# A change to a kernel

A Trainium2 kernel in raw Bass. Each change is traced through the code before it is run; then its result is given, and at the end why.

## The inputs

From the reference program:

~~~python
D_MODEL = 1024
BATCH = 1
SEQ = 1024
DEPTH = 2
DEC_BATCH = 8
DEC_SEQ = 8
PAST_LEN = 256
PAGE_SIZE = 128
N_A_LAYERS = DEPTH // 2
N_B_LAYERS = DEPTH - N_A_LAYERS
D_FF = 4 * D_MODEL
EPS = 1e-6
A_HEADS = 8
A_DK = D_MODEL // A_HEADS
A_DV = D_MODEL // A_HEADS
A_QK_W = A_HEADS * A_DK
A_V_W = A_HEADS * A_DV
A_CONV = 4
A_CHUNK = 64
A_CONV_W = 2 * A_QK_W + A_V_W
A_IN_W = A_CONV_W + A_V_W + 2 * A_HEADS
B_HEADS = 8
B_HD = D_MODEL // (2 * B_HEADS)
B_QK_W = B_HEADS * 2 * B_HD
B_V_W = B_HEADS * 2 * B_HD
ROPE_THETA = 500000.0
ROT_DIM = B_HD // 4
Q_BLOCK = 128
kernel_name = "yoco_gdn_diffattn_step"
~~~

The reference program's inputs, by name, type and shape:

~~~text
x_prompt: float32 [1, 1024, 1024]
x_sample: float32 [8, 8, 1024]
cache_k: float32 [20, 128, 8, 2, 64]
cache_v: float32 [20, 128, 8, 128]
page_table: int32 [8, 2]
state_delta: float32 [1, 8, 8, 128, 128]
state_conv: float32 [1, 8, 3, 3072]
ln_mix: float32 [2, 1024]
ln_mlp: float32 [2, 1024]
w_up: float32 [2, 1024, 4096]
w_down: float32 [2, 4096, 1024]
w_in_a: float32 [1, 1024, 4112]
conv_a: float32 [1, 4, 3072]
a_log: float32 [1, 8]
dt_bias: float32 [1, 8]
o_norm_a: float32 [1, 128]
w_out_a: float32 [1, 1024, 1024]
ln_kv: float32 [1024]
w_kv: float32 [1024, 2048]
k_norm: float32 [64]
w_q_b: float32 [1, 1024, 1024]
q_norm_b: float32 [1, 64]
lam_q1: float32 [1, 64]
lam_k1: float32 [1, 64]
lam_q2: float32 [1, 64]
lam_k2: float32 [1, 64]
subln_b: float32 [1, 128]
w_out_b: float32 [1, 1024, 1024]
~~~

## The kernel

This version passes the check below. Parts that the changes do not touch are left out, as marked.

~~~python
import math
import numpy as np
import concourse.bass as bass
from concourse import mybir
F32 = mybir.dt.float32
F32R = mybir.dt.float32r
BF16 = mybir.dt.bfloat16
I32 = mybir.dt.int32
ALU = mybir.AluOpType
ACT = mybir.ActivationFunctionType
AX = mybir.AxisListType
ds = bass.ds
P = 128
D = 1024
KC = D // P
# ... lines 16 to 20 left out
TP = 3 * GRP
WIDTH = [GRP, GRP, T - 2 * GRP]
H = 8
DH = D // H
FF = 4 * D
EPS = 1e-6
TAPS = 4
CONVW = 3 * D
U = SEQ // P + 1
# ... lines 30 to 55 left out
def rope_tables():
# ... lines 57 to 60 left out
    for m in range(2):
        for half in range(2):
            r = slice(m * B_HD + half * ROT // 2, m * B_HD + (half + 1) * ROT // 2)
            cos[r], sin[r] = np.cos(ang), np.sin(ang) * (2 * half - 1)
# ... lines 65 to 67 left out
        self.sem, self.per = nc.alloc_semaphore(name), per
    def at(self, i, k=None):
        v = i * self.per + (self.per if k is None else k)
        return max(v, 0) if isinstance(v, int) else v
class Slab:
    def __init__(self, n0, per=0, j=0):
# ... lines 74 to 76 left out
        self.half = n0 // 2 + (per // 2) * j
# ... lines 78 to 80 left out
def program(nc, x_prompt, x_sample, cache_k, cache_v, page_table, state_delta, state_conv,
            ln_mix, ln_mlp, w_up, w_down, w_in_a, conv_a, a_log, dt_bias, o_norm_a, w_out_a,
            ln_kv, w_kv, k_norm, w_q_b, q_norm_b, lam_q1, lam_k1, lam_q2, lam_k2, subln_b, w_out_b,
            y_prompt, y_sample, k_prompt, v_prompt, k_sample, v_sample,
# ... lines 85 to 87 left out
    class Region:
        def __init__(self, at):
            self.at = at
        def tensor(self, name, shape, dt=F32):
            size = int(np.prod(shape[1:])) * (2 if dt == BF16 else 4)
            t = nc.alloc_sbuf_tensor_at(name, shape, dt, offset=base + self.at)
            self.at += (size + 31) // 32 * 32
            assert self.at <= top, (name, self.at, top)
            return t
    mem = Region(0)
# ... lines 98 to 101 left out
    RAW = [mem.tensor(f"w_raw{s}", [P, KC, P]) for s in range(2)]
# ... lines 103 to 105 left out
    IDENT = mem.tensor("ident", [P, P])
# ... lines 107 to 111 left out
    work_at = mem.at
# ... lines 113 to 115 left out
    PS = nc.alloc_psum_tensor("ps", [P, 8, 512], F32)
# ... lines 117 to 121 left out
    def load_slab(sp, s, src, wide=False):
        dst = RAW[s.slot][:, :, :]
        if wide:
            dst = dst.rearrange("p (k a) c -> p k (a c)", a=2)
        sp.wait_ge(w_lo.sem, w_lo.at(s.n - 2))
        sp.dma_start(dst, src).then_inc(w_dma[s.slot], 16)
    def scale_slab(pool, s, g):
        pool.wait_ge(w_dma[s.slot], 16 * s.half + 16)
# ... lines 130 to 134 left out
    def hi_slab(act, s):
        act.wait_ge(w_scaled.sem, w_scaled.at(s.n))
        act.wait_ge(w_used.sem, w_used.at(s.n - 2))
        nc.scalar.activation(WH[s.slot][:, :, :], RAW[s.slot][:, :, :], ACT.Copy).then_inc(w_hi.sem, 1)
# ... lines 139 to 142 left out
    def slab_products(s, bank, xh, xl, ks, chunks, cols=None, first=True, last=True):
        for k in ks:
            for t, (w, x) in enumerate(((WH, xh), (WH, xl), (WL, xh))):
                wt = w[s.slot][:, k, :] if cols is None else \
                    w[s.slot][:, :, :].rearrange("p (k a) c -> p k (a c)", a=2)[:, k, cols]
                for g in range(3):
                    mm = nc.tensor.matmul(PS[:, bank + g, 0:WIDTH[g]], wt, x[:, k, g * GRP:g * GRP + WIDTH[g]],
                                          start=(k == 0 and t == 0), stop=(k == chunks - 1 and t == 2))
        return mm
# ... lines 152 to 157 left out
    mem = Region(work_at)
    XIN = [mem.tensor(f"x_in{i}", [P, D]) for i in range(4)]
# ... lines 160 to 167 left out
    SQ0 = mem.tensor("sq_token", [P, D])
    keep = Region(top - 12288)
# ... lines 170 to 185 left out
    t_tr = Steps(nc, "xy_transposed")
    t_hi = Steps(nc, "x_hi_and_y_copied_by_scalar")
    t_lo = Steps(nc, "x_lo_and_y_copied_by_vector")
# ... lines 189 to 198 left out
    def tile_width(t):
        return P if t < SEQ // P else NS
    def start_sync(sp):
        def const(dst, a, name):
            sp.dma_start(dst, nc.inline_tensor(np.ascontiguousarray(a), name).ap()).then_inc(c_in, 16)
        const(IDENT[:, :], np.eye(P, dtype=np.float32), "c_ident")
        xs = x_sample.rearrange("b q d -> (b q) d")
        for t in range(U):
            if t == 4:
# ... lines 208 to 213 left out
                for m in range(2):
                    c = slice(m * B_HD, (m + 1) * B_HD)
# ... lines 216 to 224 left out
            if t >= 4:
                sp.wait_ge(t_tr.sem, t_tr.at(t - 4))
                sp.wait_ge(t_ss.sem, t_ss.at(t - 4))
            w = tile_width(t)
            src = x_prompt[0, t * P:(t + 1) * P, :] if t < U - 1 else xs
            sp.dma_start(XIN[t % 4][0:w, :], src).then_inc(x_in[t % 4], 16)
    def start_tensor(pe):
        pe.wait_ge(c_in, 16 * N_CONST)
        for t in range(U):
            w = tile_width(t)
            pe.wait_ge(x_in[t % 4], 16 * (t // 4 + 1))
            pe.wait_ge(t_lo.sem, t_lo.at(t - 2))
            b = 4 + 2 * (t % 2)
            for k in range(KC):
                mm = nc.tensor.transpose(PS[:, b + k // 4, (k % 4) * P:(k % 4) * P + w],
                                         XIN[t % 4][0:w, k * P:(k + 1) * P], IDENT[0:w, 0:w])
            mm.then_inc(t_tr.sem, 1)
# ... lines 242 to 245 left out
        nc.tensor.transpose(PS[:, 3, 0:44], PROWS[:, :], IDENT[0:44, 0:44]).then_inc(s_tr.sem, 1)
        pe.wait_ge(s_cp.sem, s_cp.at(0))
        nc.tensor.transpose(PS[:, 3, 0:96], CROWS[:, :], IDENT[0:96, 0:96]).then_inc(s_tr.sem, 1)
# ... lines 249 to 251 left out
        pe.wait_ge(t_lo.sem, t_lo.at(U - 1))
        for r in range(24):
            mm = nc.tensor.transpose(PS[:, 4 + r // 12, (r % 12) * 24:(r % 12) * 24 + 24],
                                     SROWS[:, r * P:(r + 1) * P], IDENT[0:24, 0:24])
        mm.then_inc(s_tr.sem, 1)
    def sum_bcast(pe, t):
        pe.wait_ge(t_dg.sem, t_dg.at(t))
        w = tile_width(t)
# ... lines 260 to 263 left out
    def start_scalar(act):
        exp_ln_set()
        for t in range(U):
            w = tile_width(t)
# ... lines 268 to 273 left out
            act.wait_ge(t_tr.sem, t_tr.at(t))
            b = 4 + 2 * (t % 2)
            for half in range(2):
                ins = nc.scalar.activation(XH[:, 4 * half:4 * half + 4, t * P:t * P + w],
                                           PS[:, b + half, :].rearrange("p (k c) -> p k c", k=4)[:, :, 0:w], ACT.Copy)
            ins.then_inc(t_hi.sem, 1)
        act.wait_ge(s_tr.sem, s_tr.at(0))
        nc.scalar.activation(PAR[:, :], PS[:, 3, 0:44], ACT.Copy).then_inc(s_cp.sem, 1)
        act.wait_ge(s_tr.sem, s_tr.at(1))
        nc.scalar.activation(CW[:, :, :, :].rearrange("p a b c -> p (a b c)"), PS[:, 3, 0:96], ACT.Copy).then_inc(s_cp.sem, 1)
# ... lines 284 to 286 left out
        nc.scalar.activation(LAM[:, :], PS[:, 3, 0:2], ACT.Copy).then_inc(s_cp.sem, 1)
        act.wait_ge(s_tr.sem, s_tr.at(2))
        nc.scalar.activation(SCT[:, :, :, :, :].rearrange("p s h b w -> p (s h b w)").rearrange("p (k c) -> p k c", k=2),
                             PS[:, 4:6, 0:288], ACT.Copy).then_inc(s_cp.sem, 1)
    def start_vector(dve):
# ... lines 292 to 298 left out
        for t in range(U):
            w = tile_width(t)
            dve.wait_ge(t_ss.sem, t_ss.at(t))
            dve.wait_ge(t_bc.sem, t_bc.at(t - 2))
            nc.vector.tensor_scalar(DIAG[t % 2][0:w, 0:w], IDENT[0:w, 0:w], SSC[0:w, t:t + 1], None,
                                    ALU.mult).then_inc(t_dg.sem, 1)
            dve.wait_ge(t_hi.sem, t_hi.at(t))
            b = 4 + 2 * (t % 2)
            for half in range(2):
                c = (slice(None), slice(4 * half, 4 * half + 4), slice(t * P, t * P + w))
                ins = nc.vector.tensor_tensor(XL[c], PS[:, b + half, :].rearrange("p (k c) -> p k c", k=4)[:, :, 0:w],
                                              XH[c].bitcast(F32), ALU.subtract)
            ins.then_inc(t_lo.sem, 1)
# ... lines 312 to 320 left out
    mem = Region(work_at)
    RP = [mem.tensor(f"conv_in_prompt{i}", [P, TAPS - 1 + SEQ]) for i in range(2)]
    RS = [mem.tensor(f"conv_in_sample{i}", [P, NB, TAPS - 1 + NQ]) for i in range(2)]
    QKV = [mem.tensor(f"{n}_t", [P, UW]) for n in "qkv"]
# ... lines 325 to 337 left out
    mem.at = a_y + UW * 4
# ... lines 339 to 349 left out
    SB8 = Region(a_lt).tensor("state_sample", [P, NB, P])
    SQ = Region(a_at).tensor("squares", [P, TP])
    WT = Region(a_t).tensor("w_t", [P, U, P])
    DT = Region(a_u).tensor("decay_t", [P, UW])
    DB = Region(a_y).tensor("decay_beta_t", [P, UW])
    UZ = Region(a_y).tensor("u_by_batch", [NS, NB, P])
    RN = Region(a_k).tensor("head_rstd", [P, TP])
    mem = Region(a_lt)
# ... lines 358 to 373 left out
    def gates_sync(sp):
        sp.wait_ge(t_dg.sem, t_dg.at(U - 1))
        sp.wait_ge(s_cp.sem, s_cp.at(3))
        end = 4 * D + 2 * H
# ... lines 378 to 390 left out
    def gates_tensor(pe):
        pe.wait_ge(g_dve.sem, g_dve.at(0))
        pe.wait_ge(t_lo.sem, t_lo.at(U - 1))
# ... lines 394 to 402 left out
        for u in range(U):
            w = tile_width(u)
            mm = nc.tensor.transpose(PS[0:w, u // 3, (u % 3) * P:(u % 3 + 1) * P], BAF[:, u * P:u * P + w],
                                     IDENT[:, :])
# ... lines 407 to 417 left out
    def gates_scalar(act):
        act.wait_ge(g_pool.sem, g_pool.at(0))
        nc.scalar.activation(WBH[:, :, :], WBR[:, :, :], ACT.Copy).then_inc(g_act.sem, 1)
        act.wait_ge(t_bc.sem, t_bc.at(U - 1))
        nc.scalar.activation(RSTD[:, 0:SEQ].rearrange("p (a c) -> p a c", a=2), PS[:, 0:2, :], ACT.Ln,
                             scale=1.0 / D, bias=EPS).then_inc(n_ln.sem, 1)
        nc.scalar.activation(RSTD[:, SEQ:T], PS[:, 2, 0:NS], ACT.Ln, scale=1.0 / D, bias=EPS).then_inc(n_ln.sem, 1)
# ... lines 425 to 537 left out
    def cols(u, n=1):
        return slice(u * P, (u + n) * P)
# ... lines 540 to 543 left out
    def b3(bank, n=3):
        return PS[:, bank, 0:n * P].rearrange("p (u c) -> p u c", u=n)
    def in_slab(g, s):
        return Slab(4 * g + s) if isinstance(g, int) else Slab(4 + s, 4, g - 1)
    def half_rows(v):
        return slice(v * HB, (v + 1) * HB)
    def hcols(x, n=1):
        return slice(x * HB, (x + n) * HB)
# ... lines 552 to 557 left out
    def delta_sync(sp, h, g):
        if g is not None:
            for s in range(3):
                load_slab(sp, in_slab(g, s), w_in_a[0, :, ds(s * D + g * P, P)].rearrange("(k p) c -> p k c", p=P))
# ... lines 562 to 566 left out
        if g is not None:
            load_slab(sp, in_slab(g, 3), w_in_a[0, :, ds(3 * D + g * P, P)].rearrange("(k p) c -> p k c", p=P))
# ... lines 569 to 589 left out
    def delta_pre_tensor(pe, h):
        pe.wait_ge(d_hs.sem, d_hs.at(h))
        for G in range(NG):
            pe.wait_ge(a_ev.sem, a_ev.at(4 * h + 3, G + 1 + G // 2))
            for x in range(3):
                u = 3 * G + x
                mm = nc.tensor.matmul(PS[:, G, cols(x)], HS[:, 2, u:u + 1].to_broadcast([P, P]), IDENT[:, :],
# ... lines 597 to 599 left out
        for G in range(NG):
            if G == 2:
                pe.wait_ge(d_lt.sem, d_lt.at(h, 1))
            for other, bank in ((1, KK_BANK[G]), (0, QK_BANK[G])):
                for x in range(3):
                    c = cols(3 * G + x)
                    mm = nc.tensor.matmul(PS[:, bank, cols(x)], QKV[1][:, c], QKV[other][:, c], start=True, stop=True)
            mm.then_inc(d_kk.sem, 1)
        pe.wait_ge(a_si.sem, a_si.at(4 * h + 2))
        for G in range(NG):
            pe.wait_ge(d_ec.sem, d_ec.at(h, G + 1))
            pe.wait_ge(d_lt.sem, d_lt.at(h, G + 2))
            for x in range(3):
                u = 3 * G + x
                nc.tensor.transpose(PS[:, G, cols(x)], QKV[1][:, cols(u)], IDENT[:, :])
                mm = nc.tensor.transpose(PS[:, VT_BANK[G], cols(x)], QKV[2][:, cols(u)], IDENT[:, :])
# ... lines 616 to 630 left out
    def delta_levels_tensor(pe, h):
        def half(r):
# ... lines 633 to 675 left out
        for r in range(NR):
            half(r)
# ... lines 678 to 680 left out
        for G in range(NG):
# ... lines 682 to 684 left out
            for x in range(3):
                u = 3 * G + x
                mm = nc.tensor.matmul(PS[:, G, cols(x)], KB[:, u, :], UI[:, u, :], start=True, stop=True)
# ... lines 688 to 699 left out
    def scan_o(pe, h, t):
# ... lines 701 to 705 left out
        if t > 0:
            nc.tensor.matmul(PS[:, 4, 0:P], ST[t % 2][:, :], QD[:, cols(t)], start=True, stop=False)
        nc.tensor.matmul(PS[:, 4, 0:P], UU[t % 2][:, :], ATT[:, t, :], start=(t == 0), stop=True).then_inc(d_po.sem, 1)
        nc.tensor.matmul(PS[:, 5, 0:P], KD[:, t, :], UU[t % 2][:, :], start=True, stop=True).then_inc(d_ps.sem, 1)
    def scan_sample_u(pe, h):
        pe.wait_ge(d_uc.sem, d_uc.at(h, U - 1))
        pe.wait_ge(d_si, 16 * h + 16)
        last = U - 1
        nc.tensor.matmul(PS[:, 3, NS:P], VB[:, last, :], UI[:, last, NS:P], start=True, stop=True)
        for b in range(NB):
            nc.tensor.matmul(PS[:, 3, b * NQ:(b + 1) * NQ], SB8[:, b, :], WT[:, last, b * NQ:(b + 1) * NQ],
                             start=(b == 0), stop=False, skip_group_check=True)
        mm = nc.tensor.matmul(PS[:, 3, 0:NS], VB[:, last, :], UI[:, last, 0:NS], start=False, stop=True,
                              skip_group_check=True)
        mm.then_inc(d_pu.sem, 1)
    def scan_sample_o(pe, h):
        last = U - 1
        pe.wait_ge(d_uc.sem, d_uc.at(h, U))
        pe.wait_ge(d_oc.sem, d_oc.at(h, U - 1))
        nc.tensor.transpose(PS[:, 4, 0:P], U8T[:, :], IDENT[:, :]).then_inc(d_pu.sem, 1)
        for b in range(NB):
            nc.tensor.matmul(PS[:, 3, b * NQ:(b + 1) * NQ], SB8[:, b, :],
                             QD[:, last * P + b * NQ:last * P + (b + 1) * NQ],
                             start=(b == 0), stop=False, skip_group_check=True)
        pe.wait_ge(d_uc.sem, d_uc.at(h))
        mm = nc.tensor.matmul(PS[:, 3, 0:NS], U8[:, :], ATT[0:NS, last, 0:NS], start=False, stop=True,
                              skip_group_check=True)
        mm.then_inc(d_po.sem, 1)
    def scan_sample_state(pe, h):
        last = U - 1
        pe.wait_ge(d_uz.sem, d_uz.at(h))
        pe.wait_ge(d_st.sem, d_st.at(h, U - 1))
        for half in range(2):
            mm = nc.tensor.matmul(PS[:, 5 - half, :], KD[0:NS, last, :], UZ[:, 4 * half:4 * half + 4, :],
# ... lines 740 to 747 left out
    def delta_window_tensor(pe, h, g):
        for s in range(4):
# ... lines 750 to 757 left out
            for k in range(KC):
# ... lines 759 to 782 left out
                elif g is not None:
                    mm = slab_products(n, 0, XH, XL, [k], KC)
            if g is not None:
                mm.then_inc(w_used.sem, 1)
    def tail_tensor(pe, h, g):
# ... lines 788 to 792 left out
        for s in range(3):
            mm = nc.tensor.transpose(PS[0:27, 7, cols(s)], TAIL[:, s, :], IDENT[:, :])
        mm.then_inc(a_tp.sem, 1)
    def act_norm(act, sq, pe_s, ln, i, src, scale):
        nc.scalar.activation(SQ[:, :], src, ACT.Square).then_inc(sq.sem, 1)
# ... lines 798 to 812 left out
    def delta_main_scalar(act, h, slab):
        act.wait_ge(d_pu.sem, d_pu.at(h, 0))
        for G in range(NG):
            act.wait_ge(d_df.sem, d_df.at(h, G + 1))
            for x in range(3):
                u = 3 * G + x
                ins = nc.scalar.activation(DB[:, cols(u)], DT[:, cols(u)], ACT.Exp, bias=HS[:, 0, u:u + 1])
            ins.then_inc(d_ex.sem, 1)
            c = slice(G * GW, (G + 1) * GW)
# ... lines 822 to 826 left out
        for G in range(NG):
# ... lines 828 to 830 left out
            nc.scalar.activation(g3(VB, G), b3(VT_BANK[G]), ACT.Copy)
            act.wait_ge(d_sc.sem, d_sc.at(h, G + 1))
            for x in range(3):
                u = 3 * G + x
                ins = nc.scalar.activation(KD[:, u, :], PS[:, G, cols(x)], ACT.Copy, scale=HS[:, 4, u:u + 1])
            ins.then_inc(d_vk.sem, 1)
        for r in range(NR):
# ... lines 838 to 846 left out
            rows = slice(0, P) if L < LV - 1 else half_rows(1)
            nc.scalar.activation(gc(YY, G, n)[rows], PS[rows, G, 0:n * HB], ACT.Copy).then_inc(d_yc.sem, 1)
            if L == LV - 1:
                for v in range(2):
                    q = half_rows(v)
                    ins = nc.scalar.activation(g3(UI, G)[q, :, hcols(v)], UC[q, 3 * G:3 * G + 3, :], ACT.Copy)
                ins.then_inc(d_dc.sem, 1)
        for G in range(NG):
            act.wait_ge(d_pw.sem, d_pw.at(h, G + 1))
            act.wait_ge(d_py.sem, d_py.at(h))
            nc.scalar.activation(g3(WT, G), b3(G), ACT.Copy, scale=-1.0).then_inc(d_wc.sem, 1)
    def u_scalar(act, h, t):
        act.wait_ge(d_pu.sem, d_pu.at(h, t + 1))
        if t < U - 1:
# ... lines 861 to 864 left out
            nc.scalar.activation(UU[t % 2][:, :], PS[:, 3, 0:P], ACT.Copy, scale=HS[:, 1, t:t + 1]).then_inc(d_uc.sem, 1)
        else:
            nc.scalar.activation(U8T[:, :], PS[:, 3, 0:P], ACT.Copy).then_inc(d_uc.sem, 1)
            act.wait_ge(d_pu.sem, d_pu.at(h))
            nc.scalar.activation(U8[:, :], PS[0:NS, 4, 0:P], ACT.Copy, scale=HS[0:NS, 1, t:t + 1]).then_inc(d_uc.sem, 1)
    def o_scalar(act, h, t):
# ... lines 871 to 873 left out
        w = tile_width(t)
        nc.scalar.activation(OR[:, t * P:t * P + w],
                             PS[:, 4 if t < U - 1 else 3, 0:w], ACT.Copy).then_inc(d_oc.sem, 1)
    def delta_window_scalar(act, h, g):
        for s in range(4):
# ... lines 879 to 895 left out
            if s == 3:
# ... lines 897 to 904 left out
                if g is not None:
                    act.wait_ge(a_tp.sem, a_tp.at(g))
                    act.wait_ge(a_to, 32 * g)
                    nc.scalar.activation(TAILT[:, :, :].rearrange("p s c -> p (s c)"), PS[0:27, 7, 0:GW],
                                         ACT.Copy).then_inc(a_tc.sem, 1)
# ... lines 910 to 919 left out
    def delta_main_vector(dve, h, slab):
        dve.wait_ge(d_pu.sem, d_pu.at(h, 0))
        def differences(G):
            dve.wait_ge(d_pg.sem, d_pg.at(h, G + 1))
            for x in range(3):
                u = 3 * G + x
                ins = nc.vector.tensor_scalar(DT[:, cols(u)], PS[:, G, cols(x)], HS[:, 2, u:u + 1], 0.0,
# ... lines 927 to 954 left out
        for r in range(NR):
# ... lines 956 to 961 left out
            elif 4 <= r < 7:
                c = slice((r - 4) * GW, (r - 3) * GW)
# ... lines 964 to 981 left out
    def state_vector(dve, h, t):
# ... lines 983 to 993 left out
        for half in range(2):
            b = slice(4 * half, 4 * half + 4)
            nc.vector.tensor_tensor(SB8[:, b, :], SB8[:, b, :], PS[:, 5 - half, :].rearrange("p (b c) -> p b c", b=4),
                                    ALU.add).then_inc(d_st.sem, 1)
    def conv_tap(dve, h, g, s, w):
# ... lines 999 to 1006 left out
        for out, src in ((QKV[s][:, 0:SEQ], RP[s % 2][:, w:w + SEQ]),
                         (QKV[s][:, SEQ:T].rearrange("p (b q) -> p b q", b=NB), RS[s % 2][:, :, w:w + NQ])):
            if w == 0:
                ins = nc.vector.tensor_scalar(out, src, CWH[:, w, s:s + 1], None, ALU.mult)
            else:
                ins = nc.vector.scalar_tensor_tensor(out, src, CWH[:, w, s:s + 1], out, ALU.mult, ALU.add)
        ins.then_inc(a_cv.sem, 1)
    def evacuate(dve, g, s):
        n = in_slab(g, s).n
        if s == 3:
            dve.wait_ge(o_mu.sem, o_mu.at(g - 1))
            dve.wait_ge(w_used.sem, w_used.at(n))
            for b in range(3):
                c = slice(b * GRP, (b + 1) * GRP)
# ... lines 1021 to 1043 left out
    def qk_normed(dve, g, s):
        dve.wait_ge(q_ln.sem, q_ln.at(2 * g + s))
        src = QKV[s][:, 0:TP]
        nc.vector.scalar_tensor_tensor(src, src, DH ** -0.5 if s == 0 else 1.0, RN[:, :], ALU.mult,
# ... lines 1048 to 1121 left out
    def over_delta_heads(eng, body):
        body(0)
        with eng.Fori(1, H - 1) as h:
# ... lines 1125 to 1157 left out
        delta_window_vector(dve, None, 0)
        def body(h):
            dve.wait_ge(q_mu.sem, q_mu.at(2 * h + 1))
            delta_main_vector(dve, h, in_slab(h + 1, 0))
            delta_window_vector(dve, h, h + 1)
        over_delta_heads(dve, body)
        delta_main_vector(dve, H - 1, Slab(4 * H))
        delta_window_vector(dve, H - 1, None)
    def delta_all_gpsimd(pool):
        pool.wait_ge(s_cp.sem, s_cp.at(0))
        scale_slab(pool, Slab(0), G_MIX0)
        gates_gpsimd(pool)
        delta_window_gpsimd(pool, None, 0)
        def body(h):
            scale_slab(pool, in_slab(h + 1, 0), G_MIX0)
            delta_main_gpsimd(pool, h)
            delta_window_gpsimd(pool, h, h + 1)
        over_delta_heads(pool, body)
        scale_slab(pool, Slab(4 * H), None)
        delta_main_gpsimd(pool, H - 1)
        delta_window_gpsimd(pool, H - 1, None)
    mem = Region(mix_at)
    OL = mem.tensor("mix_lo", [P, H, TP], F32R)
    mem = Region(mix_at)
    HID0 = [mem.tensor(f"hidden0_{n}", [P, 4, TP], F32R) for n in ("hi", "lo")]
    mem = Region(work_at)
    OH = mem.tensor("mix_hi", [P, H, TP], F32R)
    ACC = mem.tensor("acc", [P, KC, TP])
# ... lines 1186 to 1192 stand in the diff
    def flat(ap):
        return ap.rearrange("p a c -> p (a c)")
    def chunk(t, m):
        return t[:, m, :] if isinstance(m, int) else flat(t[:, ds(m, 1), :])
    class Proj:
        def __init__(self, name, nb, w, mix_ready, next_gain):
            self.nb, self.w, self.next_gain = nb, w, next_gain
            self.mix_ready = mix_ready
            self.hi = Steps(nc, name + "_mix_hi")
            self.lo = Steps(nc, name + "_mix_lo")
            self.zero = Steps(nc, name + "_sum_zero")
            self.free = Steps(nc, name + "_out_read")
            self.new = Steps(nc, name + "_x_steps", 4)
            self.sq = Steps(nc, name + "_x_squared")
            self.sums = Steps(nc, name + "_square_sum")
        def slab(self, j, s):
            return Slab(self.nb + 2 * j + s) if isinstance(j, int) else Slab(self.nb + s, 2, j)
        def x_ready(self, eng, k):
            eng.wait_ge(self.new.sem, self.new.at(k))
        def load(self, sp, j, s):
            load_slab(sp, self.slab(j, s), self.w[:, ds(j * 2 * P + s * P, P)].rearrange("(k p) c -> p k c", p=P))
        def first_loads(self, sp):
            self.load(sp, 0, 0)
            self.load(sp, 0, 1)
        def sync(self, sp):
            with sp.Fori(1, KC // 2) as j:
                self.load(sp, j, 0)
                self.load(sp, j, 1)
        def tensor(self, pe):
            def body(j):
                for s in range(2):
                    n = self.slab(j, s)
                    pe.wait_ge(w_lo.sem, w_lo.at(n.n))
                    pe.wait_ge(self.free.sem, self.free.at(2 * j + s - 2))
                    for k in range(KC):
                        if isinstance(j, int) and s == 0:
                            pe.wait_ge(self.lo.sem, self.lo.at(k))
                        mm = slab_products(n, 3 * s, OH, OL, [k], KC)
                    mm.then_inc(w_used.sem, 1)
            body(0)
            with pe.Fori(1, KC // 2) as j:
                body(j)
        def scalar(self, act):
            self.mix_ready(act)
            for k in range(KC):
                nc.scalar.activation(OH[:, k, :], MIX[:, k, :], ACT.Copy).then_inc(self.hi.sem, 1)
# ... lines 1239 to 1247 left out
        def vector(self, dve):
# ... lines 1249 to 1253 left out
            def body(j):
                for s in range(2):
# ... lines 1256 to 1261 left out
                    nc.vector.tensor_tensor(grouped(t), banks(3 * s), grouped(chunk(XH, m).bitcast(F32)),
                                            ALU.add).then_inc(self.free.sem, 1)
                    dve.wait_ge(self.free.sem, self.free.at(m))
# ... lines 1265 to 1267 left out
                    nc.vector.tensor_scalar(chunk(ACC, m), t, 1.0, None, ALU.mult).then_inc(self.new.sem, 1)
# ... lines 1269 to 1286 left out
    class Mlp:
        def __init__(self, name, nb, layer, gain_col, before, next_gain, last):
            self.nb, self.layer, self.gain, self.next_gain, self.last = nb, layer, gain_col, next_gain, last
            self.before = before
            self.half = Steps(nc, name + "_down_half")
            self.free = Steps(nc, name + "_out_read")
# ... lines 1293 to 1301 left out
        def x_ready(self, eng, k):
            eng.wait_ge(self.xl.sem, self.xl.at(k))
        def steps(self, part, j):
            if part == "head":
                order, n, o, u, d, per = [("up", 0, 0)], 0, 0, 0, 0, (0, 0, 0, 0)
            elif part == "loop":
# ... lines 1308 to 1312 left out
            for kind, g, par in order:
                for s in range(4):
                    out.append((kind, g, par, s, Slab(self.nb + n, per[0], j), o + per[1] * j, o % 2,
# ... lines 1316 to 1320 left out
            after = [x[0] for x in out[1:]] + ["next" if part == "tail" else "up"]
            return [(*x, a) for x, a in zip(out, after)]
        def run(self, eng, body):
            def part(name, j):
                for x in self.steps(name, j):
                    body(name, *x)
            part("head", 0)
            with eng.Fori(0, 3) as j:
                part("loop", j)
            part("tail", 0)
# ... lines 1331 to 1336 left out
        def first_loads(self, sp):
            for s in range(2):
                self.load(sp, "up", 0, s, Slab(self.nb + s))
        def sync(self, sp):
            def body(part, kind, g, par, s, n, o, op, u, up, d, after):
                if part != "head" or s >= 2:
                    self.load(sp, kind, g, s, n)
            self.run(sp, body)
        def tensor(self, pe):
            def body(part, kind, g, par, s, n, o, op, u, up, d, after):
                first = part == "head" and s == 0
                pe.wait_ge(w_lo.sem, w_lo.at(n.n))
                if kind == "up":
                    pe.wait_ge(self.free.sem, self.free.at(o - 2))
                    for k in range(KC):
                        if first:
                            self.before.x_ready(pe, k)
                        mm = slab_products(n, 3 * op, XH, XL, [k], KC)
                    mm.then_inc(w_used.sem, 1)
                    if first:
                        pe.wait_ge(self.before.sums.sem, self.before.sums.at(KC - 1))
                        for c in range(3):
                            if c == 2:
                                pe.wait_ge(self.rs.sem, self.rs.at(0, 1))
                            nc.tensor.matmul(PS[:, 6 + c % 2, 0:WIDTH[c]], ONES[:, :], SQA[:, c * GRP:c * GRP + WIDTH[c]],
                                             start=True, stop=True).then_inc(self.ss.sem, 1)
                    return
                if s == 0:
# ... lines 1365 to 1373 stand in the diff
                if after != "next" or not self.last:
                    hi_slab(act, Next(n))
                if part == "head" and s == 0:
                    exp_ln_set()
                    for c in range(3):
                        act.wait_ge(self.ss.sem, self.ss.at(0, c + 1))
                        nc.scalar.activation(RSTD[:, c * GRP:c * GRP + WIDTH[c]], PS[:, 6 + c % 2, 0:WIDTH[c]], ACT.Ln,
                                             scale=1.0 / D, bias=EPS).then_inc(self.rs.sem, 1)
                    act.wait_ge(self.rs.sem, self.rs.at(0, 3))
                    nc.scalar.activation(RSTD[:, 0:T], RSTD[:, 0:T], ACT.Exp, scale=-0.5).then_inc(self.rs.sem, 1)
                if kind == "up":
                    t = TMP[up][:, :]
                    act.wait_ge(self.free.sem, self.free.at(o))
                    nc.scalar.activation(t, t, ACT.Square).then_inc(self.hid.sem, 1)
                    act.wait_ge(self.hid.sem, self.hid.at(u, 1))
                    nc.scalar.activation(HID[par][0][:, s, :], t, ACT.Copy).then_inc(self.hid.sem, 1)
                elif part == "tail" and g == 7 and not self.last:
                    for a in range(2):
                        m = 2 * s + a
                        act.wait_ge(self.free.sem, self.free.at(o + a))
                        nc.scalar.activation(XH[:, m, :], ACC[:, m, :], ACT.Copy).then_inc(self.xh.sem, 1)
                        act.wait_ge(self.sums.sem, self.sums.at(m, 0))
                        nc.scalar.activation(SQT[:, :], ACC[:, m, :], ACT.Square).then_inc(self.sq.sem, 1)
            self.run(act, body)
        def vector(self, dve):
            def body(part, kind, g, par, s, n, o, op, u, up, d, after):
                if after != "next" or not self.last:
                    lo_slab(dve, Next(n))
                if kind == "up":
                    dve.wait_ge(w_used.sem, w_used.at(n.n))
                    if part == "head" and s == 0:
                        dve.wait_ge(self.rs.sem, self.rs.at(0))
                    dve.wait_ge(self.lo.sem, self.lo.at(u - 2))
                    nc.vector.scalar_tensor_tensor(grouped(TMP[up][:, :]), banks(3 * op), 0.0, grouped(RSTD[:, :]),
                                                   ALU.max, ALU.mult).then_inc(self.free.sem, 1)
                    return
                for a in range(2):
                    m = 2 * s + a
                    if a == 0:
                        dve.wait_ge(self.half.sem, self.half.at(d))
                    else:
                        dve.wait_ge(w_used.sem, w_used.at(n.n))
                    if s == 0 and a == 0:
                        dve.wait_ge(self.free.sem, self.free.at(o, 0))
                    nc.vector.tensor_tensor(grouped(ACC[:, m, :]), banks(3 * ((op + a) % 2)), grouped(ACC[:, m, :]),
                                            ALU.add).then_inc(self.free.sem, 1)
                    if part == "tail" and g == 7 and not self.last:
# ... lines 1421 to 1424 left out
                        nc.vector.tensor_tensor(XL[:, m, :], ACC[:, m, :], XH[:, m, :].bitcast(F32), ALU.subtract
                                                ).then_inc(self.xl.sem, 1)
            self.run(dve, body)
        def gpsimd(self, pool):
            def body(part, kind, g, par, s, n, o, op, u, up, d, after):
                if after != "next":
                    scale_slab(pool, Next(n), self.gain if after == "up" else None)
                elif not self.last:
                    scale_slab(pool, Next(n), self.next_gain)
                if kind == "up":
                    pool.wait_ge(self.hid.sem, self.hid.at(u))
                    nc.gpsimd.tensor_tensor(HID[par][1][:, s, :], TMP[up][:, :], HID[par][0][:, s, :].bitcast(F32),
                                            ALU.subtract).then_inc(self.lo.sem, 1)
                elif part == "tail" and g == 7 and not self.last:
# ... lines 1439 to 1457 left out
    mlp1 = Mlp("mlp1", N_MLP1, 1, G_MLP1, proj_b, None, True)
    mem = Region(work_at)
# ... lines 1460 to 1464 left out
    KS = [KS0, KS1]
# ... lines 1466 to 1473 left out
    PT = [mem.tensor(f"probs_t{i}", [P, SEQ // P, P]) for i in range(2)]
# ... lines 1475 to 1491 left out
    PGT = Region(cw_at).tensor("page_numbers", [1, NB * NPG], I32)
    MASKF = Region(ks1_at).tensor("masks_f32", [P, 4 * P + NS])
    KCT = Region(probs1_at).tensor("cache_keys_t", [P, NB * NPG, P])
    VR = MIX[:, H - 1, :]
# ... lines 1496 to 1542 left out
    def att_load(sp, j, a, s):
        src = w_q_b[0] if s == 1 else w_kv
        off = a * P + (D if s == 2 else 0)
        load_slab(sp, att_slab(j, a, s), src[:, ds(j * 2 * P + off, P)].rearrange("(k p) c -> p k c", p=P))
# ... lines 1547 to 1549 left out
    def over_heads(eng, body):
        body(0, 0)
        body(0, 1)
        with eng.Fori(1, H // 2 - 1) as j:
# ... lines 1554 to 1559 left out
    def gcols(g):
        return slice(g * GRP, (g + 1) * GRP)
    def att_sync(sp):
# ... lines 1563 to 1568 left out
        for n, full in enumerate((np.eye(P), np.where(k > q, NEG, 0.0))):
            for part in range(2):
                rows = full[part * B_HD:(part + 1) * B_HD]
                mask[:, (2 * n + part) * P:(2 * n + part + 1) * P] = np.concatenate([rows, rows])
        q, k = (np.arange(P) % NS)[:, None], np.arange(NS)[None, :]
        mask[:, 4 * P:] = np.where((q // NQ == k // NQ) & (k % NQ <= q % NQ), 0.0, NEG)
        for dst, a, name in ((COS[:, :], tables[:, 0], "c_cos"), (SIN[:, :], tables[:, 1], "c_sin"),
# ... lines 1576 to 1578 left out
            sp.dma_start(dst, nc.inline_tensor(np.ascontiguousarray(a.astype(np.float32)), name).ap()).then_inc(b_in, 16)
# ... lines 1580 to 1583 left out
        def key_pages(h, before=None):
            head = ds(h, 1)
            for n in range(NB * NPG):
                src = cache_k[pages[n], :, head, :, :].rearrange("a t b m d -> (a t b) (m d)")
                if n == 0 and before is not None:
                    sp.wait_ge(b_pv.sem, b_pv.at(before, SAMPLE_AT + 1))
                sp.dma_start(CP[:, n, :], src).then_inc(b_kin, 16)
        def swap(a, i):
# ... lines 1592 to 1594 left out
            for m in range(2):
                one, two = (slice(m * B_HD + c * ROT // 2, m * B_HD + (c + 1) * ROT // 2) for c in range(2))
# ... lines 1597 to 1603 left out
        def body(j, a):
            h = 2 * j + a
            last = is_head(j, a, H - 1)
            if not last:
                att_load(sp, j, a + 1, 2)
            head, cols_h = ds(h, 1), ds(h * P, P)
            for n in range(NB * NPG):
                src = cache_v[pages[n], :, head, :].rearrange("a t b d -> (a t b) d")
# ... lines 1612 to 1615 left out
                sp.dma_start(CP[:, n, :], src).then_inc(b_vin, 16)
# ... lines 1617 to 1623 left out
            if last:
# ... lines 1625 to 1637 left out
    def map_rows(m):
        return slice(m * B_HD, (m + 1) * B_HD)
    def unit_products(s, bank, g, ks):
        for k in ks:
            for t, (w, x) in enumerate(((WH, XH), (WH, XL), (WL, XH))):
                mm = nc.tensor.matmul(PS[:, bank, 0:WIDTH[g]], w[s.slot][:, k, :], x[:, k, g * GRP:g * GRP + WIDTH[g]],
                                      start=(k == 0 and t == 0), stop=(k == KC - 1 and t == 2))
        return mm
    def kq_sum(pe, h, s, g, bank):
        i = 2 * h + s
        pe.wait_ge(b_sq.sem, b_sq.at(i, g + 1))
        nc.tensor.matmul(PS[:, bank, 0:GRP], BO64[:, :], SQB[:, (3 * s + g) % 2, :],
# ... lines 1650 to 1656 left out
    def scores(pe, h, a, i):
        K, Q = KS[a]
        d = slice((i % 4) * P, (i % 4 + 1) * P)
# ... lines 1660 to 1674 left out
        for part in range(2):
            for m in range(2):
                mm = nc.tensor.matmul(PS[:, score_bank(i, m) + i // 4, d], IDH[map_rows(m), part, :],
                                      MDH[map_rows(m), part, :], start=False, stop=part == 1)
                if part == 1:
                    mm.then_inc(b_s.sem, 1)
    def probs_transpose(pe, h, i):
# ... lines 1682 to 1686 left out
        for t in range(i + 1):
            mm = nc.tensor.transpose(PS[:, 4 + t // 4, (t % 4) * P:(t % 4 + 1) * P], PB[i % 2][:, 0, t * P:(t + 1) * P],
                                     IDENT[:, :])
# ... lines 1690 to 1710 left out
    def out_sum(pe, h, p):
        pe.wait_ge(b_oc.sem, b_oc.at(h, 2 * p + 2))
        i = out_tile(p)
        w = tile_width(i)
        mm = nc.tensor.matmul(PS[:, 6, SUMS:SUMS + w], ONES[:, :], SQO[p % 2][:, 0:w], start=True, stop=i == NT)
        if i < NT:
            mm = nc.tensor.matmul(PS[:, 6, SUMS:SUMS + w], SC[:, i, 3, 0:1].to_broadcast([P, P]), IDENT[:, :],
                                  start=False, stop=True)
        mm.then_inc(b_os.sem, 1)
    def att_first_head_tensor(pe):
        for s in range(3):
            n = att_slab(0, 0, s)
            pe.wait_ge(w_lo.sem, w_lo.at(n.n))
            if s == 1:
                pe.wait_ge(mlp0.free.sem, mlp0.free.at(95))
            if s == 2:
                pe.wait_ge(b_ev.sem, b_ev.at(0, 3))
            for k in range(KC):
# ... lines 1729 to 1740 left out
                mm = slab_products(n, 3 * (s % 2), XH, XL, [k], KC)
# ... lines 1742 to 1749 left out
    def att_tensor(pe):
        pe.wait_ge(mlp0.free.sem, mlp0.free.at(94))
        att_first_head_tensor(pe)
        def body(j, a):
            h = 2 * j + a
            first, last = is_head(j, a, 0), is_head(j, a, H - 1)
            K = KS[a][0]
            def cache_keys(r):
# ... lines 1758 to 1762 left out
                for x in range(4):
                    mm = nc.tensor.transpose(PS[:, 4 + r % 2, x * P:(x + 1) * P], CP[:, 4 * r + x, :], IDENT[:, :])
# ... lines 1765 to 1774 left out
            for g in range(3):
                for x in range(3):
                    u = 3 * g + x
                    w = tile_width(u)
                    mm = nc.tensor.transpose(PS[0:w, g, x * P:(x + 1) * P], K[:, u * P:u * P + w], IDENT[:, :])
# ... lines 1780 to 1785 left out
            for g, bank in enumerate((3, 7, 5)):
                if bank == 5:
                    pe.wait_ge(b_pc.sem, b_pc.at(h))
                for x in range(3):
                    u = 3 * g + x
                    w = tile_width(u)
                    mm = nc.tensor.transpose(PS[0:w, bank, x * P:(x + 1) * P], VR[:, u * P:u * P + w], IDENT[:, :])
# ... lines 1793 to 1813 left out
            if last:
# ... lines 1815 to 1908 left out
    def att_ln(act, h, s, g, bank):
# ... lines 1910 to 1913 left out
        nc.scalar.activation(RNB[:, gcols(g)], PS[:, bank, 0:GRP], ACT.Ln, scale=1.0 / B_HD, bias=EPS
# ... lines 1915 to 1920 left out
    def att_out(act, h, p):
        w = tile_width(out_tile(p))
# ... lines 1923 to 1925 left out
        nc.scalar.activation(OTB[p % 2][:, 0:w], PS[:, 6, 0:w], ACT.Copy).then_inc(b_oc.sem, 1)
        nc.scalar.activation(SQO[p % 2][:, 0:w], PS[:, 6, 0:w], ACT.Square).then_inc(b_oc.sem, 1)
    def att_out_rstd(act, h, p):
        w = tile_width(out_tile(p))
# ... lines 1930 to 1935 left out
    def att_scalar(act):
        exp_ln_set()
        hi_slab(act, att_slab(0, 0, 1))
        for c in range(3):
            act.wait_ge(b_sum.sem, b_sum.at(0, c + 1))
            nc.scalar.activation(RSTD[:, c * GRP:c * GRP + WIDTH[c]], PS[:, 6 + c % 2, 0:WIDTH[c]], ACT.Ln,
                                 scale=1.0 / D, bias=EPS).then_inc(b_rs.sem, 1)
# ... lines 1943 to 1956 left out
        def body(j, a):
            h = 2 * j + a
            first, last = is_head(j, a, 0), is_head(j, a, H - 1)
            def cache_keys(r):
# ... lines 1961 to 1963 left out
                nc.scalar.activation(KCT[:, 4 * r:4 * r + 4, :].rearrange("p n c -> p (n c)"), PS[:, 4 + r % 2, :],
                                     ACT.Copy).then_inc(b_pc.sem, 1)
            def to_token(dst, banks_of, ready, done, out_sem):
                act.wait_ge(out_sem, 32 * h)
                if dst is VT:
                    act.wait_ge(b_pv.sem, b_pv.at(h, 0))
                for g in range(3):
                    act.wait_ge(ready.sem, ready.at(h, g + 1))
                    b = banks_of[g]
                    if g < 2:
                        nc.scalar.activation(dst[:, 3 * g:3 * g + 3, :], b3(b), ACT.Copy).then_inc(done.sem, 1)
                    else:
                        nc.scalar.activation(dst[:, 6:8, :], b3(b, 2), ACT.Copy)
                        nc.scalar.activation(dst[0:NS, 8, :], PS[0:NS, b, 2 * P:3 * P], ACT.Copy).then_inc(done.sem, 1)
# ... lines 1978 to 2005 left out
            def probs_t(i):
# ... lines 2007 to 2011 left out
                dst = PT[i % 2][:, 0:i + 1, :].rearrange("p t c -> p (t c)")
                src = PS[:, 4:6, :].rearrange("p b c -> p (b c)")[:, 0:(i + 1) * P]
                nc.scalar.activation(dst, src, ACT.Copy).then_inc(b_tc.sem, 1)
# ... lines 2015 to 2017 left out
            nc.scalar.activation(PTS[:, 0:2, :].rearrange("p n c -> p (n c)"), PS[:, 5, 0:2 * NS], ACT.Copy)
            nc.scalar.activation(PTS[0:NS, 2, :], PS[0:NS, 5, 2 * NS:3 * NS], ACT.Copy).then_inc(b_sc.sem, 1)
            if last:
# ... lines 2021 to 2085 left out
    def att_vector(dve):
        def constants():
# ... lines 2088 to 2092 left out
            nc.vector.tensor_copy(IDB[:, :], IDENT[:, :]).then_inc(b_ct.sem, 1)
# ... lines 2094 to 2099 left out
        def unit_out(a, s, g, bank):
            dst = VR if s == 2 else KS[a][s][:, :]
            nc.vector.tensor_tensor(dst[:, gcols(g)], PS[:, bank, 0:GRP], RSTD[:, gcols(g)], ALU.mult
# ... lines 2103 to 2112 left out
        def mix(h, p):
            i = out_tile(p)
            w = tile_width(i)
# ... lines 2116 to 2149 left out
        def body(j, a):
            h = 2 * j + a
            first, last = is_head(j, a, 0), is_head(j, a, H - 1)
# ... lines 2153 to 2199 left out
            def unit(index, s, g, bank):
                dve.wait_ge(b_un.sem, b_un.at(h, index + 1))
                unit_out(n, s, g, bank)
            def last_unit(s, bank):
                dve.wait_ge(w_used.sem, w_used.at(att_slab(j, a + 1, s).n))
                unit_out(n, s, 2, bank)
            for i in range(NT):
                if i == 6 and not last:
# ... lines 2208 to 2210 left out
                if not last:
# ... lines 2212 to 2223 left out
                if not last:
# ... lines 2225 to 2238 left out
                    elif i == 5:
                        rope(n, h + 1, 0, 2)
                        normed(n, h + 1, 1)
                    elif i == 6:
                        rope(n, h + 1, 1, 0)
                    elif i == 7:
                        rope(n, h + 1, 1, 1)
                        rope(n, h + 1, 1, 2)
                        lo_slab(dve, att_slab(j, a + 2, 0))
                        last_unit(2, 7)
        over_heads(dve, body)
        mix(H - 1, NT - 1)
        mix(H - 1, NT)
    def att_gpsimd(pool):
        scale_slab(pool, att_slab(0, 0, 1), G_MIX1)
        scale_slab(pool, att_slab(0, 0, 2), G_KV)
        scale_slab(pool, att_slab(0, 1, 0), G_KV)
        scale_slab(pool, att_slab(0, 1, 1), G_MIX1)
        def body(j, a):
            if is_head(j, a, H - 1):
                return
            end = is_head(j, a, H - 2)
            scale_slab(pool, att_slab(j, a + 1, 2), G_KV)
            if end:
                pool.wait_ge(w_scaled.sem, w_scaled.at(att_slab(j, a + 1, 2).n))
                scale_slab(pool, att_slab(j, a + 2, 0), None)
            else:
# ... lines 2266 to 2300 stand in the diff
        delta_all_sync(sp)
        proj_a.sync(sp)
        mlp0.first_loads(sp)
        mlp0.sync(sp)
        att_first_loads(sp)
        att_sync(sp)
        proj_b.sync(sp)
        mlp1.first_loads(sp)
        mlp1.sync(sp)
        result_sync(sp)
        sp.wait_ge(d_so, 32 * H)
        sp.wait_ge(a_to, 32 * H)
        sp.wait_ge(b_ko, 32 * H)
        sp.wait_ge(b_vo, 32 * H)
    @block_stack.tensor
    def _(pe):
        start_tensor(pe)
        delta_all_tensor(pe)
        proj_a.tensor(pe)
        mlp0.tensor(pe)
        att_tensor(pe)
        proj_b.tensor(pe)
        mlp1.tensor(pe)
        result_tensor(pe)
    @block_stack.scalar
    def _(act):
        start_scalar(act)
        delta_all_scalar(act)
        proj_a.scalar(act)
        mlp0.scalar(act)
# ... lines 2331 to 2337 stand in the diff
        delta_all_vector(dve)
        proj_a.vector(dve)
        mlp0.vector(dve)
# ... lines 2341 to 2347 stand in the diff
        proj_a.gpsimd(pool)
        mlp0.gpsimd(pool)
        att_gpsimd(pool)
        proj_b.gpsimd(pool)
        mlp1.gpsimd(pool)
    block_cm.__exit__(None, None, None)
_INS = ["x_prompt", "x_sample", "cache_k", "cache_v", "page_table", "state_delta", "state_conv",
        "ln_mix", "ln_mlp", "w_up", "w_down", "w_in_a", "conv_a", "a_log", "dt_bias", "o_norm_a", "w_out_a",
        "ln_kv", "w_kv", "k_norm", "w_q_b", "q_norm_b", "lam_q1", "lam_k1", "lam_q2", "lam_k2", "subln_b", "w_out_b"]
_OUTS = [(1, SEQ, D), (NB, NQ, D), (1, SEQ, H, 2, B_HD), (1, SEQ, H, 2 * B_HD), (NB, NQ, H, 2, B_HD),
         (NB, NQ, H, 2 * B_HD), (1, 1, H, DH, DH), (1, NB, H, DH, DH), (1, 1, TAPS - 1, CONVW),
         (1, NB, TAPS - 1, CONVW)]
def kernel(**inputs):
    import concourse.bacc as _bacc
    from concourse.bass_utils import run_bass_kernel_spmd as _run
    nc = _bacc.Bacc("TRN2", target_bir_lowering=False, num_devices=1, dynamic_dma_scratch_size=1024)
    arrays, args = {}, []
    for name in _INS:
        a = np.ascontiguousarray(inputs[name])
        arrays[f"in_{name}"] = a
        args.append(nc.dram_tensor(f"in_{name}", a.shape, mybir.dt.from_np(a.dtype), kind="ExternalInput").ap())
    for i, shape in enumerate(_OUTS):
        args.append(nc.dram_tensor(f"out_{i}", shape, F32, kind="ExternalOutput").ap())
    program(nc, *args)
    r = _run(nc, [arrays], core_ids=[0])
    return tuple(r.results[0][f"out_{i}"] for i in range(len(_OUTS)))
~~~

## The check

Each version is built for the chip and then run in the instruction-level simulator with its race detector on. The run must end, and the outputs must be finite and agree with the reference within bounds. A version can fail by a data race, a semaphore race, a deadlock, NaN or inf, wrong values, a read of memory that it has not written, or a refusal by the build. The simulator fills memory that was never written with NaN and refuses most reads of bytes that still belong to an earlier tile.

## Change 1, to the kernel above

~~~diff
--- before.py
+++ after.py
@@ -1186,7 +1186,7 @@
     TMP = [mem.tensor(f"tmp{i}", [P, TP]) for i in range(2)]
     SQT = mem.tensor("sq_chunk", [P, TP])
     SQA = mem.tensor("sq_sum", [P, TP])
-    YT = Region(work_at).tensor("y_rows", [P, 2, D])
+    YT = Region(0).tensor("y_rows", [P, U, D])
     mem = Region(work_at)
     HID1 = [mem.tensor(f"hidden1_{n}", [P, 4, TP], F32R) for n in ("hi", "lo")]
     HID = [HID0, HID1]
@@ -1365,9 +1365,15 @@
                     pe.wait_ge(self.lo.sem, self.lo.at(4 * g + 3))
                 for a in range(2):
                     pe.wait_ge(self.free.sem, self.free.at(o + a - 2))
-                    mm = slab_products(n, 3 * ((op + a) % 2), HID[par][0], HID[par][1], range(4), 4,
-                                       cols=slice(a * P, (a + 1) * P))
+                    ending = self.last and part == "tail" and g == 7 and s == 3
+                    for k in range(4):
+                        mm = slab_products(n, 3 * ((op + a) % 2), HID[par][0], HID[par][1], [k], 4,
+                                           cols=slice(a * P, (a + 1) * P))
+                        if ending and k < 3:
+                            result_transposes(pe, 4 * a + k, 0)
                     mm.then_inc(self.half.sem if a == 0 else w_used.sem, 1)
+                    if ending:
+                        result_transposes(pe, 4 * a + 3, 0)
             self.run(pe, body)
         def scalar(self, act):
             def body(part, kind, g, par, s, n, o, op, u, up, d, after):
@@ -2266,35 +2272,53 @@
                 scale_slab(pool, att_slab(j, a + 2, 0), G_KV)
                 scale_slab(pool, att_slab(j, a + 2, 1), G_MIX1)
         over_heads(pool, body)
-    y_cp = [t_hi, t_lo]
     y_out = [nc.alloc_semaphore(f"y_out{i}") for i in range(2)]
     def result_sync(sp):
+        for half in range(2):
+            for t in range(U):
+                w = tile_width(t)
+                c = slice(half * 512, half * 512 + 512)
+                sp.wait_ge(t_hi.sem, t_hi.at((half + 1) * U + t))
+                if half == 1:
+                    sp.wait_ge(t_lo.sem, t_lo.at(U + t))
+                dst = y_prompt[0, t * P:(t + 1) * P, c] if t < U - 1 else y_sample.rearrange("b q d -> (b q) d")[:, c]
+                sp.dma_start(dst, YT[0:w, t, c]).then_inc(y_out[half], 16)
+        for half in range(2):
+            sp.wait_ge(y_out[half], 16 * U)
+    def result_transposes(pe, t, half):
+        w = tile_width(t)
+        if half == 0:
+            bank = 6 + t % 2
+            if t >= 2:
+                pe.wait_ge(t_hi.sem, t_hi.at(U + t - 2))
+        else:
+            bank = t % 6
+            if t >= 6:
+                pe.wait_ge(t_hi.sem, t_hi.at(2 * U + t - 6))
+                pe.wait_ge(t_lo.sem, t_lo.at(U + t - 6))
+        for k in range(4):
+            mm = nc.tensor.transpose(PS[0:w, bank, k * P:(k + 1) * P], ACC[:, 4 * half + k, t * P:t * P + w],
+                                     IDENT[:, :])
+        mm.then_inc(t_tr.sem, 1)
+    def result_tensor(pe):
+        result_transposes(pe, U - 1, 0)
+        pe.wait_ge(mlp1.free.sem, mlp1.free.at(95))
+        for t in range(U):
+            result_transposes(pe, t, 1)
+    def result_scalar(act):
         for t in range(U):
             w = tile_width(t)
-            for c in y_cp:
-                sp.wait_ge(c.sem, c.at(U + t))
-            dst = y_prompt[0, t * P:(t + 1) * P, :] if t < U - 1 else y_sample.rearrange("b q d -> (b q) d")
-            sp.dma_start(dst, YT[0:w, t % 2, :]).then_inc(y_out[t % 2], 16)
-        sp.wait_ge(y_out[0], 16 * ((U + 1) // 2))
-        sp.wait_ge(y_out[1], 16 * (U // 2))
-    def result_tensor(pe):
-        pe.wait_ge(mlp1.free.sem, mlp1.free.at(95))
+            act.wait_ge(t_tr.sem, t_tr.at(U + t))
+            nc.scalar.activation(YT[0:w, t, 0:512], PS[0:w, 6 + t % 2, :], ACT.Copy).then_inc(t_hi.sem, 1)
         for t in range(U):
             w = tile_width(t)
-            b = 4 * (t % 2)
-            for c in y_cp:
-                pe.wait_ge(c.sem, c.at(U + t - 2))
-            for k in range(KC):
-                mm = nc.tensor.transpose(PS[0:w, b + k // 4, (k % 4) * P:(k % 4 + 1) * P],
-                                         ACC[:, k, t * P:t * P + w], IDENT[:, :])
-            mm.then_inc(t_tr.sem, 1)
-    def result_copy(eng, copy, half):
+            act.wait_ge(t_tr.sem, t_tr.at(2 * U + t))
+            nc.scalar.activation(YT[0:w, t, 512:768], PS[0:w, t % 6, 0:256], ACT.Copy).then_inc(t_hi.sem, 1)
+    def result_vector(dve):
         for t in range(U):
             w = tile_width(t)
-            eng.wait_ge(t_tr.sem, t_tr.at(U + t))
-            if t >= 2:
-                eng.wait_ge(y_out[t % 2], 16 * (t // 2))
-            copy(YT[0:w, t % 2, half * 512:(half + 1) * 512], PS[0:w, 4 * (t % 2) + half, :]).then_inc(y_cp[half].sem, 1)
+            dve.wait_ge(t_tr.sem, t_tr.at(2 * U + t))
+            nc.vector.tensor_copy(YT[0:w, t, 768:1024], PS[0:w, t % 6, 256:512]).then_inc(t_lo.sem, 1)
     @block_stack.sync
     def _(sp):
         start_sync(sp)
@@ -2331,7 +2355,7 @@
         att_scalar(act)
         proj_b.scalar(act)
         mlp1.scalar(act)
-        result_copy(act, lambda dst, src: nc.scalar.activation(dst, src, ACT.Copy), 0)
+        result_scalar(act)
     @block_stack.vector
     def _(dve):
         start_vector(dve)
@@ -2341,7 +2365,7 @@
         att_vector(dve)
         proj_b.vector(dve)
         mlp1.vector(dve)
-        result_copy(dve, nc.vector.tensor_copy, 1)
+        result_vector(dve)
     @block_stack.gpsimd
     def _(pool):
         delta_all_gpsimd(pool)
~~~

### Trace

1. Hunks in order.
- YT moves from `Region(work_at)`, `[P, 2, D]`, to `Region(0)`, `[P, U, D]`: 9·1024·4 = 36864 bytes a partition, offset 0.
- `Mlp.tensor`: for the last down step of mlp1 (tail, g 7, s 3) the products are cut by k, and `result_transposes(pe, t, 0)` for t = 0..7 goes between them. It touches banks 6 and 7, `t_tr` and `t_hi`.
- The result functions are rewritten. Half 0 covers chunks 0-3 and banks 6/7, copied by scalar alone. Half 1 covers chunks 4-7 and banks 0-5, copied by scalar (columns 0:256) and vector (256:512). `t_hi` gains 2U increments, `t_lo` U. `y_out[half]` counts nine DMAs each.
- Scalar and vector call `result_scalar` and `result_vector`.

2. Are the accumulation groups still the same? `slab_products(..., [k], 4, cols=...)` is called for k = 0,1,2,3. `start` is true at k 0, t 0, and `stop` at k 3, t 2. The order within each group matches `range(4)`. The transposes between them write bank 6 or 7, while the products write banks 0-2 or 3-5. A first-flag clear acts only on its own 2 KiB bank, so no partial sum is lost. `mm.then_inc` sits on the k = 3 product, before the fourth transpose, so `half` and `w_used` keep their counts.

3. Are ACC chunks 0-3 final when the early transposes read them? Mlp has 32 up steps with one `free` each and 32 down steps with two, 96 in all. `free.at(95)` as the last index agrees. At s = 3, o = 94, and a = 0 waits for `free.at(92)`, value 93. Chunks 2 and 3 were added at indices 90 and 91 (s = 1, m = 2s + a). All four chunks are therefore complete. Vector is meanwhile writing chunks 5 to 7 only, which are disjoint bytes.

4. Banks 6 and 7 at t = 0 and 1 carry no new wait. Their last printed readers in mlp1 are the scalar `Ln` instructions of the head. Those lead to the `Exp` on `rs`, vector waits `self.rs.at(0)` before raising `free`, and tensor waits on `free` from the third output block on. The ordering exists long before the tail.

5. Semaphore counts, U = 9. The start raises `t_tr`, `t_hi` and `t_lo` to 9 each.
- Half 0, t = 0: tensor raises `t_tr` to 10; scalar waits `t_tr.at(9)` = 10, then raises `t_hi` to 10.
- t = 2: tensor waits `t_hi.at(9)` = 10, and bank 6 has been read.
- t = 7: waits `t_hi.at(14)` = 15, the copy of t = 5, bank 7.
- t = 8, from `result_tensor`: waits `t_hi.at(15)` = 16, the copy of t = 6, bank 6.
- Half 1, t = 0: `t_tr` goes to 19; scalar and vector both wait `at(18)` = 19.
- t = 6: bank 0 again, waits `t_hi.at(18)` = 19 and `t_lo.at(9)` = 10, both copies of t = 0.
- t = 8: bank 2, waits `t_hi` 21 and `t_lo` 12, the copies of t = 2.
Every threshold lies on the one chain that raises its semaphore.

6. Could tensor, blocked on `t_hi` inside mlp1, starve scalar? After s = 2 scalar has only `hi_slab` for the s = 3 slab, which needs `w_used` of s = 1. At s = 3 `after` is "next" and `last` is true, so nothing is issued and `result_scalar` begins. It needs `t_tr` 10, which tensor raises before its first blocking wait. No cycle. Vector's wait on `half` is met by the a = 0 k = 3 product, preceded only by t = 0..2; t = 2 needs one scalar copy. This closes too.

7. Which bytes does YT cover? The allocations at offset 0 (lines 98-101) are left out. The allocations of XH and XL are not in print; if they are first, each has KC rows of at least 1088 floats, 34816 bytes or more, and 36864 falls inside the pair. Their last reads in mlp1 are the up products of group 7, earlier on the tensor queue than the down steps, and matmuls complete in order. Scalar's first YT write waits for `t_tr` behind them. HID0 at `mix_at` would be a danger only below 36864, which the printed lines do not show.

8. Output DMAs: half 0 waits `t_hi.at(U + t)`; half 1 waits `t_hi.at(2U + t)` and `t_lo.at(U + t)`. Each row and half has its own YT bytes, so dropping the old `y_out` slot wait loses nothing. The final wait is 144 on each semaphore, the full nine DMAs. DRAM columns are disjoint between halves.

9. Operand shapes: the transpose input is `[128, w]`, the output `PS[0:w, bank, 128]`, fp32, identity 128×128; for t = 8 w is 64. The closure name `result_transposes` is bound before the engine blocks run.

10. Who uses a half-1 bank together? Both copy loops wait for the same count:
`act.wait_ge(t_tr.sem, t_tr.at(2 * U + t))` and then `PS[0:w, t % 6, 0:256]`;
`dve.wait_ge(t_tr.sem, t_tr.at(2 * U + t))` and then `PS[0:w, t % 6, 256:512]`.
For t = 0, both start at `t_tr` = 19 on bank 0, partitions 0-127. No wait in either loop names the other's semaphore; tensor's `t_hi`/`t_lo` waits at t = 6 protect its own writes and do not order these two reads. The same happens for bank 1 at t = 1, bank 5 at t = 5, and bank 2 at t = 8.

11. Do disjoint columns excuse it? The Trainium skill's PSUM page says that a scalar read and a vector read of one bank and quadrant collide even at disjoint columns, raise an error and return wrong data; guarding goes by bank, not address. The removed code gave scalar bank `4 * (t % 2)` and vector the next one, so the exposure is new.

12. Weighing: counts, accumulation, ACC readiness, slot reuse and deadlock all close. The unordered pair on banks 0-5 stands on every schedule, because nothing orders the two reads. The doubt is whether the race detector counts two reads of one bank as a conflict; if it looks only for pairs with a write, the values are right and the version passes. Forecast: a PSUM bank conflict between the scalar and vector copies of half 1.

Verdict before the run: it fails with a data race (chance of passing: 45 in 100).

### Result

The version failed with a data race.

~~~text
PsumBankConflict: PSUM bank conflict (core 0): Activation READ(ps) and the earlier DVE READ(ps) both use PSUM bank 0, partitions 0-31, and nothing orders them: the earlier instruction is DVE instruction #2287 and engine Activation is only synchronized with DVE instructions through #2286.
Prior Instruction I-21406 : DVE TensorCopy wait:S[xy_transposed]>=19 out=[dt.float32@y_rows_144_set+768:[[9216, 128], [1, 256]]] in=[dt.float32@ps_set+256:[[4096, 128], [1, 256]]]  update:S[x_lo_and_y_copied_by_vector]++1
Current Instruction I-17883 : ACT Activation wait:S[xy_transposed]>=19 out=[dt.float32@y_rows_144_set+512:[[9216, 128], [1, 256]]] in=[dt.float32@ps_set:[[4096, 128], [1, 256]], 0, 1, 0] func=ActivationFunctionType.Copy  update:S[x_hi_and_y_copied_by_scalar]++1
~~~

## Trying a fix

Step 10 found it: `xy_transposed` >= 19 releases the Activation read of `ps` and DVE #2287 together on bank 0, partitions 0-31. A repair can order every half-1 pair; making vector wait for scalar's `t_hi.at(2 * U + t)` does so and leaves the column split intact.

~~~diff
--- before.py
+++ after.py
@@ -2319,4 +2319,5 @@
             w = tile_width(t)
             dve.wait_ge(t_tr.sem, t_tr.at(2 * U + t))
+            dve.wait_ge(t_hi.sem, t_hi.at(2 * U + t))
             nc.vector.tensor_copy(YT[0:w, t, 768:1024], PS[0:w, t % 6, 256:512]).then_inc(t_lo.sem, 1)
     @block_stack.sync
~~~

Scalar's copy of tile t raises `t_hi` to 19 + t, exactly the count vector now awaits, so each bank is read by scalar and then by vector. Tensor reuses banks 0-2 only after both counts. Scalar waits for nothing from vector directly, and its wait on tensor at t = 6 needs only the earlier copies of t = 0, so no cycle appears. The left-out layout under `YT` remains a small risk. Chance of passing: 91 in 100.

The patched version passed the check.

The run confirms that one added wait in `result_vector` satisfies the check; the patched version was not run on a chip. The patch cures the fault: every half-1 bank now has scalar's read before vector's. It gives up the overlap of the two reads of one tile, while reads of different tiles may still overlap. The mirror-image wait, scalar on `t_lo` in `result_scalar`, would be another place to mend.

## Why change 1 failed

The deciding rule stands in the message and in the Trainium skill's PSUM page: two engines may not have unordered accesses to one bank and quadrant.

The removed `result_copy` read `4 * (t % 2) + half`, so for one tile the two engines always had different banks.

The fault is real on trn2 wherever the two reads overlap in time: the page reports measured collisions of a scalar read with a vector read that raise the error, and the colliding readers mostly get wrong data.

The trace in hindsight. Steps 10 and 11 decided it, with the bank, the shared count and the missing order all correct.

Step 1 is too narrow in "for the last down step of mlp1 (tail, g 7, s 3) the products are cut by k": `for k in range(4)` runs in every down step of both `Mlp` objects, and only the transposes are limited by `ending`. The order of products is unchanged, so nothing followed from it.

Step 7 rested on left-out allocations and on a guess that `XH` and `XL` come first.

The result settles the doubt of step 12: the checker does count two reads of one bank. The pass of the patched version, which keeps `Region(0)` and the same semaphores, reports no fault in those parts in the simulator.

To carry over. When a PSUM evacuation is split between scalar and vector after one shared semaphore count, compare the banks and quadrants of every pair of reads that no wait orders, whether for the same t or not; disjoint columns do not help. Two unordered reads of one bank and quadrant by two engines already conflict.
